# A change to a kernel

A Trainium2 kernel in Tile. Each change is traced through the code before it is run; then its result is given, and at the end why.

## The inputs

From the reference program:

~~~python
D_MODEL = 1024
BATCH = 1
SEQ = 1024
DEPTH = 1
POOL_WINDOWS = (2, 4, 8, 16)
N_POOL_GROUPS = len(POOL_WINDOWS)
POOL_GROUP_DIM = D_MODEL // 8
POOL_W = N_POOL_GROUPS * POOL_GROUP_DIM
FOX_HEADS = 8
FOX_HEAD_DIM = 64
FOX_W = FOX_HEADS * FOX_HEAD_DIM
Q_BLOCK = 128
OFF_POOL = 0
OFF_Q = OFF_POOL + POOL_W
OFF_K = OFF_Q + FOX_W
OFF_V = OFF_K + FOX_W
OFF_F = OFF_V + FOX_W
OFF_GP = OFF_F + FOX_HEADS
OFF_GF = OFF_GP + D_MODEL
IN_W = OFF_GF + D_MODEL
N_MEM = 256
X_HEADS = 4
X_HEAD_DIM = 128
X_W = X_HEADS * X_HEAD_DIM
D_FF = 2816
CONV_WIDTH = 3
RMS_EPS = 1e-6
kernel_name = "hybrid_pool_fox_memxattn_convffn"
_drawn_inputs = setup_inputs
def setup_inputs(seed: int = 0) -> dict:
    key = jax.random.key(seed)
    ks = jax.random.split(key, 32)
    L, D = DEPTH, D_MODEL
    f32 = jnp.float32
    def nrm(k, shape, fan_in):
        return jax.random.normal(k, shape, f32) * (fan_in ** -0.5)
    def gain(k):
        return 1.0 + 0.05 * jax.random.normal(k, (L, D), f32)
    b_forget = (jnp.linspace(1.0, 5.0, FOX_HEADS, dtype=f32)[None, :]
                + 0.1 * jax.random.normal(ks[5], (L, FOX_HEADS), f32))
    return {
        "x": jax.random.normal(ks[0], (BATCH, SEQ, D), f32),
        "mem": jax.random.normal(ks[1], (BATCH, N_MEM, D), f32),
        "mix_pre_g": gain(ks[2]),
        "mix_post_g": gain(ks[3]),
        "w_in": nrm(ks[4], (L, D, IN_W), D),
        "b_forget": b_forget,
        "pool_w": nrm(ks[6], (L, N_POOL_GROUPS, POOL_GROUP_DIM, POOL_GROUP_DIM), POOL_GROUP_DIM),
        "pool_scale": 1.0 + 0.1 * jax.random.normal(ks[7], (L, POOL_W), f32),
        "w_pool_br": nrm(ks[8], (L, POOL_W, D), POOL_W),
        "w_fox_br": nrm(ks[9], (L, FOX_W, D), FOX_W),
        "w_mix_out": nrm(ks[10], (L, D, D), D),
        "xa_pre_g": gain(ks[11]),
        "xa_post_g": gain(ks[12]),
        "mem_g": gain(ks[13]),
        "w_xq": nrm(ks[14], (L, D, X_W), D),
        "w_xkv": nrm(ks[15], (L, D, 2 * X_W), D),
        "w_xo": nrm(ks[16], (L, X_W, D), X_W),
        "ffn_pre_g": gain(ks[17]),
        "ffn_post_g": gain(ks[18]),
        "w_up": nrm(ks[19], (L, D, 2 * D_FF), D),
        "conv_w": nrm(ks[20], (L, CONV_WIDTH, 2 * D_FF), CONV_WIDTH),
        "conv_b": 0.01 * jax.random.normal(ks[21], (L, 2 * D_FF), f32),
        "w_down": nrm(ks[22], (L, D_FF, D), D_FF),
    }
def setup_inputs(seed=0):
    import zlib
    import numpy as np
    out = dict(_drawn_inputs(seed))
    spreads = {}
    factors = {'conv_b': 7.643}
    for name, (base, spread) in spreads.items():
        noise = np.random.default_rng([zlib.crc32(name.encode()), seed]).standard_normal(out[name].shape)
        drawn = base * np.exp(spread * noise) if base else spread * noise
        out[name] = __import__('jax').numpy.asarray(drawn.astype(out[name].dtype))
    for name, factor in factors.items():
        out[name] = (out[name] * factor).astype(out[name].dtype)
    return out
~~~

## The kernel

This version passes the check below. Parts that the changes do not touch are left out, as marked.

~~~python
import math
from contextlib import ExitStack
import concourse.bass as bass
import concourse.tile as tile
from concourse import mybir
from concourse.masks import make_identity
from concourse._compat import with_exitstack
F32 = mybir.dt.float32
F32R = mybir.dt.float32r
BF16 = mybir.dt.bfloat16
AF = mybir.ActivationFunctionType
ALU = mybir.AluOpType
AX = mybir.AxisListType
P = 128
S = 1024
D = 1024
M = 256
NH = 8
DH = 64
XH = 4
FF = 2816
NJ = FF // P
KT = D // P
NT = S // P
EPS = 1e-6
NEG = -1e30
WINDOWS = (2, 4, 8, 16)
VF = 4 * DH + NH
@with_exitstack
def hybrid_kernel(ctx, tc, out, x, xT, g_col, mem, gains, b_forget, w_fm, w_v0, w_v1, pool_w, pool_scale,
                  w_pool_br, w_fox_br, w_mix_out, w_xq, w_xk, w_xv, w_xo, w_up, conv_w, conv_b,
                  w_down):
    nc = tc.nc
    const = ctx.enter_context(tc.tile_pool(name="const", bufs=1))
    sm = ctx.enter_context(tc.tile_pool(name="sm", bufs=16))
    ap = ctx.enter_context(tc.tile_pool(name="ap", bufs=50))
    ps = ctx.enter_context(tc.tile_pool(name="ps", bufs=4, space=bass.MemoryType.PSUM))
    dram = ctx.enter_context(tc.tile_pool(name="dram", bufs=1, space=bass.MemoryType.DRAM))
    mix_post_g, xa_pre_g, xa_post_g, mem_g, ffn_pre_g, ffn_post_g = (
        gains[k] for k in ("mix_post", "xa_pre", "xa_post", "mem", "ffn_pre", "ffn_post"))
    uid = [0]
    def nm(s):
        uid[0] += 1
        return f"{s}_{uid[0]}"
    def slot(shape=(P, 1024), dt=F32, s="a"):
        return ap.tile(list(shape), dt, tag="A", name=nm(s))
    class Features:
        def __init__(self, s="h"):
            self.parts = [slot((P, 2, 512), F32R, s=s) for _ in range(KT // 2)]
        def __getitem__(self, ix):
            return self.parts[ix[1] // 2][:, ix[1] % 2]
        def pair(self, k2, c):
            return self.parts[k2][:, :, c]
    def small(cols=1, s="s"):
        return sm.tile([P, cols], F32, tag=f"s{cols}", name=nm(s))
    wide = [ps.tile([P, 1024], F32, tag=f"w{i}", name=f"wide{i}", bufs=1) for i in range(2)]
    banks = [ps.tile([P, 512], F32, tag=f"b{i}", name=f"bank{i}", bufs=1) for i in range(4)]
    rings = {}
    def ring(**kinds):
        rings.clear()
        for k, ids in kinds.items():
            rings[k] = [list(ids), 0]
    def bank(kind="q"):
        r = rings[kind]
        r[1] += 1
        return banks[r[0][(r[1] - 1) % len(r[0])]]
    wcount = [0]
    def wbank():
        wcount[0] += 1
        return wide[(wcount[0] - 1) % 2]
    def halves(w):
        return [w[:, :512], w[:, 512:]]
    ring(q=(0, 1, 2, 3))
    def f32(a):
        return a.bitcast(F32)
    def split(hi, lo, src):
        nc.scalar.activation(hi, src, AF.Copy)
        nc.vector.tensor_tensor(lo, src, f32(hi), ALU.subtract)
    def column_halves(k2, n):
        return w_mix_out[k2][:, :, n * 512:(n + 1) * 512]
    stream = [w_fm[4 + h] for h in range(NH)] + [w_fm[i] for i in (3, 2, 1, 0)]
    for first, br in ((12, w_pool_br), (20, w_fox_br)):
        for m in range(8):
            stream += [w_fm[first + m], br[m]]
            if first == 20 and m == 5:
                stream += [w_xk[i] for i in range(XH)]
            if first == 20 and m == 6:
                stream += [w_xv[i] for i in range(4)]
    for half in range(2):
        stream += [column_halves(k2, n) for n in range(2) for k2 in range(4)]
    stream += [w_xq[0], w_xq[1]]
    for j in range(NJ):
        stream += [w_up[j], w_up[NJ + j]]
    issued, taken = [], [0]
    def in_order(dma):
        tc.keep_in_program_order(dma)
    class Chunk:
        def __init__(self, pieces, j):
            self.pieces, self.j = pieces, j
        def __getitem__(self, ix):
            c = ix[1]
            return self.pieces[c.start // 512][:, self.j, c.start % 512:(c.stop - 1) % 512 + 1]
    def new_raw():
        return slot(s="wr")
    def issue():
        src = stream[len(issued)]
        cols = 1
        for d in src.shape[1:]:
            cols *= d
        raw = new_raw()
        dst = raw[:, :cols]
        if len(src.shape) == 3:
            dst = dst.rearrange("p (k n) -> p k n", k=src.shape[1])
        dma = nc.sync.dma_start(out=dst, in_=src)
        if len(issued) < 2:
            in_order(dma)
        pieces = [slot((P, 2, 512), F32R, s="w") for _ in range(0, cols, 512)]
        hi, lo = Chunk(pieces, 0), Chunk(pieces, 1)
        for c in range(0, cols, 512):
            split(hi[:, c:c + 512], lo[:, c:c + 512], raw[:, c:c + 512])
        issued.append((hi, lo))
    def wload(ahead=1):
        while len(issued) < min(taken[0] + 1 + ahead, len(stream)):
            issue()
        taken[0] += 1
        return issued[taken[0] - 1]
    def mm3(o, lh, ll, rh, rl, start, stop):
        nc.tensor.matmul(o, lh, rh, start=start, stop=False)
        nc.tensor.matmul(o, lh, rl, start=False, stop=False)
        nc.tensor.matmul(o, ll, rh, start=False, stop=stop)
    ident = const.tile([P, P], F32, name="ident")
    make_identity(nc, ident)
    maskb = const.tile([P, P], F32, name="maskb")
    nc.gpsimd.memset(maskb, 0.0)
    nc.gpsimd.affine_select(out=maskb, in_=maskb, compare_op=ALU.is_ge, fill=NEG, base=0,
                            pattern=[[-1, P]], channel_multiplier=1)
    mhalf = const.tile([P, NT], F32, name="mhalf")
    nc.gpsimd.memset(mhalf, -0.5)
    rcnt = const.tile([P, 16], F32, name="rcnt")
    for t in range(16):
        nc.gpsimd.memset(rcnt[:, t:t + 1], 1.0 / (t + 1))
    zf = const.tile([P, NT, NH], F32, name="zf")
    def gain_tile(g, eng=None):
        t = slot(s="g")
        (eng or nc.gpsimd).dma_start(out=t, in_=g.partition_broadcast(P))
        return t
    def rstd_of(ss):
        ms = small()
        nc.gpsimd.tensor_scalar(ms, ss, 1.0 / D, EPS, ALU.mult, ALU.add)
        r = small()
        nc.gpsimd.tensor_tensor(r, ms, mhalf[:, :1], ALU.pow)
        return r
    def norm_to(h, src, g):
        ss = small()
        nc.scalar.activation(h, src, AF.Square, accum_out=ss)
        r = rstd_of(ss)
        nc.vector.scalar_tensor_tensor(h, src, r, g, ALU.mult, ALU.mult)
    def scale_to(h, src):
        ss = small()
        nc.scalar.activation(h, src, AF.Square, accum_out=ss)
        r = rstd_of(ss)
        nc.scalar.activation(h, src, AF.Copy, scale=r)
    def transpose_pair(pair, dst, k2s=range(KT // 2), gain=None):
        for k2 in k2s:
            b = bank("q").rearrange("p (k t) -> p k t", k=2)
            for kk in range(2):
                for t in range(2):
                    nc.tensor.transpose(b[:, kk, t * P:(t + 1) * P],
                                        pair[t][:, (2 * k2 + kk) * P:(2 * k2 + kk + 1) * P], ident)
            hi, lo = dst(k2)
            if gain is None:
                split(hi, lo, b)
                continue
            for kk in range(2):
                gk = gain[:, 2 * k2 + kk:2 * k2 + kk + 1]
                nc.scalar.activation(hi[:, kk], b[:, kk], AF.Copy, scale=gk)
                nc.vector.scalar_tensor_tensor(lo[:, kk], b[:, kk], gk, f32(hi[:, kk]), ALU.mult, ALU.subtract)
    def feature_major(w, hT, o, halves=(0, 1), nk=KT, off=0):
        wh, wl = w
        for k in range(nk):
            ks = slice((off + k) * P, (off + k + 1) * P)
            st, sp = k == 0, k == nk - 1
            for h in halves:
                nc.tensor.matmul(o[h], wh[:, ks], hT[h][0][:, k], start=st, stop=False)
            for h in halves:
                nc.tensor.matmul(o[h], wh[:, ks], hT[h][1][:, k], start=False, stop=False)
            for h in halves:
                nc.tensor.matmul(o[h], wl[:, ks], hT[h][0][:, k], start=False, stop=sp)
    h1q = [[slot(dt=F32R, s="h") for _ in range(KT)] for _ in range(2)]
    class Tokens:
        def __init__(self, j, hf):
            self.j, self.off = j, hf * 512
        def __getitem__(self, ix):
            k, tt = ix[1], ix[2] if len(ix) > 2 else slice(0, 512)
            return h1q[self.j][k][:, self.off + tt.start:self.off + tt.stop]
    h1 = [[Tokens(j, hf) for j in range(2)] for hf in range(2)]
    g_cols = const.tile([P, 3, KT], F32, name="g_cols")
    gcol = g_cols[:, 0]
    ones = const.tile([P, P], F32, name="ones")
    nc.vector.memset(ones, 1.0)
    xr = [slot(s="x") for _ in range(3)]
# ... lines 202 to 206 left out
    rawv = [[slot((P, 2, n), s="wvr") for c in range(4)] for n in (VF, 256)]
    def load_raw(half, c):
        src = (w_v0, w_v1)[half][c]
        in_order(nc.sync.dma_start(out=rawv[half][c].rearrange("p k n -> p (k n)"), in_=src))
    in_order(nc.sync.dma_start(out=g_cols, in_=g_col))
    six = [h for w in wide for h in halves(w)] + banks[:2]
    for k in range(KT):
        xt = xr[k % 3]
        parts = [slice(0, 256), slice(256, 512), slice(512, S)] if k == 0 else [slice(0, S)]
        for c in parts:
            in_order(nc.sync.dma_start(out=xt[:, c], in_=xT[k][:, c]))
            if k % 2 == 0 and c.start == 0:
                load_raw(0, k // 2)
        gk = gcol[:, k:k + 1]
        for c in parts:
            hi, lo = (h1q[j][k][:, c] for j in range(2))
            nc.scalar.activation(hi, xt[:, c], AF.Copy, scale=gk)
            nc.vector.scalar_tensor_tensor(lo, xt[:, c], gk, f32(hi), ALU.mult, ALU.subtract)
            if k % 2 == 0 and c.start == 0:
                split(wv0[k // 2][0], wv0[k // 2][1], rawv[0][k // 2])
        if k == 0:
            nc.scalar.activation(sqsum, xt, AF.Square)
        else:
            s_ = sq[k % 2]
            nc.scalar.activation(s_, xt, AF.Square)
            nc.vector.tensor_add(sqsum[:, :512], sqsum[:, :512], s_[:, :512])
            nc.gpsimd.tensor_add(sqsum[:, 512:], sqsum[:, 512:], s_[:, 512:])
        wh, wl = (w[:, k % 2] for w in wv0[k // 2])
        for t in range(6):
            hh, tt = h1[t // 4], slice((t % 4) * P, (t % 4 + 1) * P)
            mm3(six[t][:, :VF], hh[0][:, k, tt], hh[1][:, k, tt], wh, wl, k == 0, k == KT - 1)
    for c in range(4):
        load_raw(1, c)
    bf_bc = const.tile([P, NH], F32, name="bf_bc")
    in_order(nc.sync.dma_start(out=bf_bc, in_=b_forget.partition_broadcast(P)))
    psc = const.tile([P, 4], F32, name="psc")
    in_order(nc.sync.dma_start(out=psc, in_=pool_scale))
    cwt = const.tile([P, 3, 2 * NJ], F32, name="cwt")
    in_order(nc.sync.dma_start(out=cwt, in_=conv_w))
    cbt = const.tile([P, 2 * NJ], F32, name="cbt")
    in_order(nc.sync.dma_start(out=cbt, in_=conv_b))
    for c in range(4):
        split(wv1[c][:, 0], wv1[c][:, 1], rawv[1][c])
    b = banks[2]
    for t in range(NT):
        nc.tensor.matmul(b[:, t:t + P], sqsum[:, t * P:(t + 1) * P], ones, start=True, stop=True)
    ms = const.tile([P, NT], F32, name="ms")
    nc.vector.tensor_scalar(ms, b[:, :NT], 1.0 / D, EPS, ALU.mult, ALU.add)
    r1 = const.tile([P, NT], F32, name="r1")
    for c in (slice(0, 2), slice(2, NT)):
        nc.gpsimd.tensor_tensor(r1[:, c], ms[:, c], mhalf[:, c], ALU.pow)
    def v_out(t, half, o):
        r = r1[:, t:t + 1]
        ov = o[:, :256].rearrange("p (h d) -> p h d", d=DH)
        v = vt[half][t // 2][:, t % 2]
        nc.scalar.activation(v[:, :, :DH], ov, AF.Copy, scale=r)
        nc.vector.scalar_tensor_tensor(v[:, :, DH:], ov, r, f32(v[:, :, :DH]), ALU.mult, ALU.subtract)
        if half == 0:
            nc.vector.scalar_tensor_tensor(zf[:, t], o[:, 256:VF], r, bf_bc, ALU.mult, ALU.add)
    def v_products(t, half, o):
        hh, tt = h1[t // 4], slice((t % 4) * P, (t % 4 + 1) * P)
        for k in range(KT):
            wh, wl = ((w[:, k % 2] for w in wv0[k // 2]) if half == 0 else
                      (wv1[k // 2][:, j, k % 2] for j in range(2)))
            n = VF if half == 0 else 256
            mm3(o[:, :n], hh[0][:, k, tt], hh[1][:, k, tt], wh, wl, k == 0, k == KT - 1)
# ... lines 273 to 288 left out
    def tiny(s):
        return sm.tile([P, NT * NH], F32, tag="tiny", name=nm(s), bufs=5)
    zz = zf.rearrange("p t h -> p (t h)")
    e_, s_, q_, d_, s2_ = (tiny(t) for t in ("e", "s", "q", "d", "s2"))
# ... lines 293 to 310 left out
    qksc = const.tile([P, 1], F32, name="qksc")
# ... lines 312 to 321 left out
    crow = dram.tile([4, NH, S], F32, name="crow")
# ... lines 323 to 344 left out
    LEAD = 6
    def project(h):
        j = h % 2
        wh, wl = wload()
# ... lines 349 to 372 left out
        for c0 in range(0, n, 512):
# ... lines 374 to 384 left out
    rd = dram.tile([NH // 2, 2, S], F32, name="rd")
    def normalise(hp_, sums):
        r = sm.tile([P, 2 * NT], F32, tag="rs", name=nm("rs"), bufs=2)
        nc.vector.reciprocal(r, sums.rearrange("p a t -> p (a t)"))
        b = bank("m")
        nc.tensor.transpose(b[:2 * NT, :P], r, ident)
        rt = sm.tile([2 * NT, P], F32, tag="rt", name=nm("rt"), bufs=1)
        nc.vector.tensor_copy(rt, b[:2 * NT, :P])
        nc.gpsimd.dma_start(out=rd[hp_].rearrange("a (t p) -> (a t) p", p=P), in_=rt)
        rb = slot(s="rb")
        for a in range(2):
            nc.gpsimd.dma_start(out=rb[a * DH:(a + 1) * DH], in_=rd[hp_, a].partition_broadcast(DH))
        nc.vector.tensor_mul(o_raw[hp_], o_raw[hp_], rb)
    def step(gen, n):
        for _ in range(n):
            next(gen, None)
# ... lines 401 to 403 left out
        wh, wl = wload()
# ... lines 405 to 419 left out
    tiles = [(h, i) for h in range(NH) for i in range(NT)]
    rows, row_sums = {}, {}
    def ahead(n):
        if n < len(tiles):
            h, i = tiles[n]
            if h % 2 == 0 and i == 0:
                row_sums[h // 2] = sm.tile([P, 2, NT], F32, tag="sums", name=nm("sums"), bufs=2)
            rows[n] = softmax_rows(h, i, row_sums[h // 2][:, h % 2, i:i + 1])
    ahead(0)
    for h in range(NH):
        if h % 2 == 0:
            o_raw[h // 2] = slot(s="o")
        for c in range(4):
# ... lines 433 to 462 left out
            t64 = sm.tile([DH, 256], F32, tag="t64", name=nm("t64"), bufs=2)
# ... lines 464 to 479 left out
        bufs = [slot(s="ws") for _ in range(min(gi + 1, 2))]
# ... lines 481 to 494 left out
    def mix_group(gi, pld):
        ph, pl = pld
        gs = slice(gi * P, (gi + 1) * P)
        for hf in range(2):
            c = slice(hf * 512, (hf + 1) * 512)
            b = bank()
            mm3(b, pwh[:, gs], pwl[:, gs], ph[:, c], pl[:, c], True, True)
            nc.scalar.activation(mixed[gi][0][:, c], b, AF.Copy, scale=psc[:, gi:gi + 1])
            nc.vector.scalar_tensor_tensor(mixed[gi][1][:, c], b, psc[:, gi:gi + 1], f32(mixed[gi][0][:, c]),
                                           ALU.mult, ALU.subtract)
    t1 = [slot(s="t1") for _ in range(8)]
    def gate():
        w = wload()
        og = wbank()
        feature_major(w, h1, halves(og))
        sg = slot(s="sg")
        nc.vector.tensor_mul(sg, og, r1b)
        nc.scalar.activation(sg, sg, AF.Sigmoid)
        return sg
    def branch(m, sg, src, combine):
        br = wload()
        ob = [bank("q"), bank("q")]
        for k in range(4):
            ks = slice(k * P, (k + 1) * P)
            for hf in range(2):
                c = slice(hf * 512, (hf + 1) * 512)
                mm3(ob[hf], br[0][:, ks], br[1][:, ks], src[k][0][:, c], src[k][1][:, c], k == 0, k == 3)
        for hf in range(2):
            combine(m, slice(hf * 512, (hf + 1) * 512), sg, ob[hf])
    def put(m, c, sg, b):
        nc.vector.tensor_mul(t1[m][:, c], b, sg[:, c])
    def add(m, c, sg, b):
        nc.vector.tensor_mul(sg[:, c], b, sg[:, c])
        nc.vector.tensor_add(t1[m][:, c], t1[m][:, c], sg[:, c])
# ... lines 529 to 545 left out
        hi, lo = slot((P, S), F32R, s="oh"), slot((P, S), F32R, s="ol")
        split(hi, lo, o_raw[j])
        ofox.append((hi, lo))
    def memory_keys():
        for h in range(XH):
            w = wload()
            if h % 2 == 0:
                b = halves(wbank())
            for k in range(KT):
                ks = slice(k * P, (k + 1) * P)
                mh, ml = (mT[k // 4][j][:, k % 4] for j in range(2))
                mm3(b[h % 2][:, :M], w[0][:, ks], w[1][:, ks], mh, ml, k == 0, k == KT - 1)
            if h % 2:
                for a in range(2):
                    split(kx[0][:, h - 1 + a], kx[1][:, h - 1 + a], b[a][:, :M])
    def memory_values():
        b = [bank("q"), bank("q")]
        for c in range(4):
            w = wload()
            for t in range(2):
                for kk in range(2):
                    k = 2 * c + kk
                    mh, ml = (mT[k // 4][j][:, k % 4, t * P:(t + 1) * P] for j in range(2))
                    ns = slice(kk * 512, (kk + 1) * 512)
                    mm3(b[t], mh, ml, w[0][:, ns], w[1][:, ns], k == 0, k == KT - 1)
        for t in range(2):
            split(vx[0][:, t], vx[1][:, t], b[t])
    for m in range(8):
# ... lines 574 to 578 left out
        if m == 6:
            msr = [slot((P, 2, 512), F32R, s="ms") for _ in range(2)]
            for k in range(2):
                split(msr[k][:, 0], msr[k][:, 1], t1[k][:, :512])
            vx = [slot((P, 2, 512), F32R, s="vx") for _ in range(2)]
            memory_values()
        if m == 2:
# ... lines 586 to 588 left out
            for t in range(2):
# ... lines 590 to 592 left out
                norm_to(hm, mt, gm)
                mn.append(hm)
        if m == 4:
            transpose_pair(mn, lambda k2: tuple(mT[k2 // 2][j][:, 2 * (k2 % 2):2 * (k2 % 2) + 2, :]
                                                for j in range(2)))
    x1d = dram.tile([S, D], F32, name="x1d")
    x2d = dram.tile([S, D], F32, name="x2d")
    def post_norm_add(yg, ss, xt):
        r = rstd_of(ss)
        nc.vector.scalar_tensor_tensor(xt, yg, r, xt, ALU.mult, ALU.add)
    def sum2(s2):
        s1 = small()
        nc.gpsimd.tensor_add(s1, s2[:, 0:1], s2[:, 1:2])
        return s1
    g_post, g_pre = gain_tile(mix_post_g), gain_tile(xa_pre_g)
    h2 = [(Features(), Features()) for _ in range(2)]
    def mix_out_products(half, between=()):
        c = slice(half * 512, (half + 1) * 512)
        ys = [slot(s="y") for _ in range(4)]
        s2s = [small(2, s="ss") for _ in range(4)]
        between = list(between)
        for n in range(2):
            acc = [h for w in wide for h in halves(w)] if n == 0 else banks
            for k2 in range(KT // 2):
                wh, wl = wload()
                for kk in range(2):
                    k = 2 * k2 + kk
                    msp = msr[k % 2]
                    if (half, n, k) not in ((0, 0, 0), (0, 0, 1)):
                        with tc.high_priority():
                            split(msp[:, 0], msp[:, 1], t1[k][:, c])
                    ns = slice(kk * 512, (kk + 1) * 512)
                    for t in range(4):
                        tt = slice(t * P, (t + 1) * P)
                        mm3(acc[t], msp[:, 0, tt], msp[:, 1, tt], wh[:, ns], wl[:, ns], k == 0, k == KT - 1)
                    if k > 2 and between:
                        between.pop(0)()
            for t in range(4):
                ns = slice(n * 512, (n + 1) * 512)
                nc.scalar.activation(junk, acc[t], AF.Square, accum_out=s2s[t][:, n:n + 1])
                nc.vector.tensor_mul(ys[t][:, ns], acc[t], g_post[:, ns])
        return ys, s2s
    def mix_out_norms(half, ys, s2s):
        for t in range(4):
            tg = half * 4 + t
            xt = xts[tg]
            post_norm_add(ys[t], sum2(s2s[t]), xt)
            nc.gpsimd.dma_start(out=x1d[tg * P:(tg + 1) * P, :], in_=xt)
            norm_to(ys[t], xt, g_pre)
    def h2_part(half, ys, t, k2s):
        transpose_pair((ys[t], ys[t + 1]),
                       lambda k2: tuple(h2[half][j].pair(k2, slice(t * P, (t + 2) * P)) for j in range(2)), k2s)
    junk = slot((P, 512), s="junk")
    xts = []
    def residuals(half):
        for tg in range(half * 4, half * 4 + 4):
            xts.append(slot(s="xr"))
            nc.gpsimd.dma_start(out=xts[-1], in_=x[tg * P:(tg + 1) * P, :])
    residuals(0)
    y0 = mix_out_products(0)
    mix_out_norms(0, *y0)
    parts = [lambda t=t, k2=k2: h2_part(0, y0[0], t, (k2, k2 + 1)) for t in (0, 2) for k2 in (0, 2)]
    ring(q=(0, 1, 2, 3))
    y1 = mix_out_products(1, parts)
    residuals(1)
    mix_out_norms(1, *y1)
# ... lines 659 to 661 left out
    for h in (2, 3):
        wq.append((slot(dt=F32R, s="wqh"), slot(dt=F32R, s="wql")))
        raw = new_raw()
        nc.sync.dma_start(out=raw, in_=w_xq[h])
        split(*wq[h], raw)
    def xqueries(hf):
        for h in range(XH):
            o = wbank()[:, :512]
            for k in range(KT):
                ks = slice(k * P, (k + 1) * P)
                mm3(o, wq[h][0][:, ks], wq[h][1][:, ks], h2[hf][0][:, k], h2[hf][1][:, k], k == 0, k == KT - 1)
                if k < KT - 1:
                    yield
            nc.scalar.activation(xq[hf][h][:, 0], o, AF.Copy, scale=scale)
            nc.vector.scalar_tensor_tensor(xq[hf][h][:, 1], o, scale, f32(xq[hf][h][:, 0]),
                                           ALU.mult, ALU.subtract)
            yield
    step(xqueries(0), 99)
    ring(q=(0, 1, 2, 3))
    for t in (0, 2):
        h2_part(1, y1[0], t, range(4))
    woh, wol = ([slot(dt=F32R, s=s) for _ in range(4)] for s in ("woh", "wol"))
    for k in range(4):
        raw = new_raw()
        nc.sync.dma_start(out=raw, in_=w_xo[k * P:(k + 1) * P, :])
        split(woh[k], wol[k], raw)
    g_post = gain_tile(xa_post_g)
    ring(s=(0, 1), t=(2,), a=(3,), q=(0, 1))
    pxr = [slot((P, 2, 2, M), s="px") for _ in range(2)]
    pxn = [0]
    def xscores(pair, t):
        half, tt = t // 4, slice((t % 4) * P, (t % 4 + 1) * P)
        px = pxr[pxn[0] // 2 % 2][:, pxn[0] % 2]
        pxn[0] += 1
        mx, sums, r = small(2), small(2), small(2)
        b = bank("s").rearrange("p (h m) -> p h m", h=2)
        for a in range(2):
            h = 2 * pair + a
            mm3(b[:, a], xq[half][h][:, 0, tt], xq[half][h][:, 1, tt], kx[0][:, h], kx[1][:, h], True, True)
        nc.vector.tensor_reduce(mx, b, AX.X, ALU.max, negate=True)
        for a in range(2):
# ... lines 703 to 707 left out
    def xtranspose(t, px, pT):
        qc = slice((t % 2) * P, (t % 2 + 1) * P)
        b = bank("t").rearrange("p (h m t) -> p h m t", h=2, m=2)
        for a in range(2):
            for mt in range(2):
                nc.tensor.transpose(b[:, a, mt], px[:, a, mt * P:(mt + 1) * P], ident)
        split(pT[0][:, :, :, qc], pT[1][:, :, :, qc], b)
    def xvalues(pair, pT):
        ox = slot((P, 2, 2, 256), F32R, s="ox")
        b = bank("a").rearrange("p (a t) -> p a t", a=2)
        for a in range(2):
            h = 2 * pair + a
            hs = slice(h * P, (h + 1) * P)
            for mt in range(2):
                mm3(b[:, a], vx[0][:, mt, hs], vx[1][:, mt, hs], pT[0][:, a, mt], pT[1][:, a, mt], mt == 0, mt == 1)
        split(ox[:, 0], ox[:, 1], b)
        return ox
    yrs = {}
    def xout(q4, ox):
        xr2 = [slot(s="xr") for _ in range(2)]
        yrs[q4] = [slot(s="y") for _ in range(2)]
        for t in range(2):
            tg = 2 * q4 + t
            nc.gpsimd.dma_start(out=xr2[t], in_=x1d[tg * P:(tg + 1) * P, :])
        for t in range(2):
            tt = slice(t * P, (t + 1) * P)
            tg = 2 * q4 + t
            xt, y = xr2[t], yrs[q4][t]
            b = wbank()
            for k in range(XH):
                for n in range(2):
                    ns = slice(n * 512, (n + 1) * 512)
                    o = ox[k // 2]
                    mm3(b[:, ns], o[:, 0, k % 2, tt], o[:, 1, k % 2, tt], woh[k][:, ns], wol[k][:, ns],
                        k == 0, k == 3)
                if k < XH - 1:
                    yield
            ss = small()
            nc.scalar.activation(y, b, AF.Square, accum_out=ss)
            nc.vector.tensor_mul(y, b, g_post)
            post_norm_add(y, ss, xt)
            nc.gpsimd.dma_start(out=x2d[tg * P:(tg + 1) * P, :], in_=xt)
            scale_to(y, xt)
            yield
    h3 = []
    def xtrans(q4, k2s=range(4)):
        if len(h3) <= q4 // 2:
            h3.append((Features(), Features()))
        c0 = (q4 % 2) * 256
        transpose_pair(yrs[q4], lambda k2: tuple(h3[q4 // 2][j].pair(k2, slice(c0, c0 + 256))
                                                 for j in range(2)), k2s, g_cols[:, 2])
    def xattend(q4, fill):
        pT = [[slot((P, 2, 2, 256), F32R, s="pT") for _ in range(2)] for _ in range(2)]
        t0 = 2 * q4
        px = [xscores(0, t0), xscores(0, t0 + 1)]
        fill(0)
        px += [xscores(1, t0), xscores(1, t0 + 1)]
        fill(1)
        xtranspose(t0, px[0], pT[0])
        fill(2)
        xtranspose(t0 + 1, px[1], pT[0])
        fill(3)
        xtranspose(t0, px[2], pT[1])
        ox = [xvalues(0, pT[0])]
        fill(4)
        xtranspose(t0 + 1, px[3], pT[1])
        fill(5)
        ox.append(xvalues(1, pT[1]))
        return ox
    filler = xqueries(1)
    ox = xattend(0, lambda i: step(filler, 5))
    step(filler, 99)
    for q4 in range(4):
        units = xout(q4, ox)
        if q4 < 3:
            ox = xattend(q4 + 1, lambda i: step(units, 1))
        else:
            step(units, 6)
        if 0 < q4:
            xtrans(q4 - 1, (0, 1))
        step(units, 1)
        if 0 < q4:
# ... lines 790 to 794 left out
    def conv(dst, o, m, hf, zt):
        w0, w1, w2 = (cwt[:, i, m:m + 1] for i in range(3))
        b, d = o[hf], dst[:, hf * 512:(hf + 1) * 512]
        nc.scalar.activation(d, b, AF.Identity, bias=cbt[:, m:m + 1], scale=w2)
        nc.vector.scalar_tensor_tensor(d[:, 1:], b[:, :511], w1, d[:, 1:], ALU.mult, ALU.add)
        nc.vector.scalar_tensor_tensor(d[:, 2:], b[:, :510], w0, d[:, 2:], ALU.mult, ALU.add)
        if hf == 0:
            nc.vector.tensor_copy(zt, b[:, 510:512])
        else:
            nc.vector.scalar_tensor_tensor(d[:, 0:1], zt[:, 1:2], w1, d[:, 0:1], ALU.mult, ALU.add)
            nc.vector.scalar_tensor_tensor(d[:, 0:2], zt, w0, d[:, 0:2], ALU.mult, ALU.add)
    def conv_wide(dst, b, m):
        w0, w1, w2 = (cwt[:, i, m:m + 1] for i in range(3))
        nc.scalar.activation(dst, b, AF.Identity, bias=cbt[:, m:m + 1], scale=w2)
        nc.vector.scalar_tensor_tensor(dst[:, 1:], b[:, :S - 1], w1, dst[:, 1:], ALU.mult, ALU.add)
        nc.vector.scalar_tensor_tensor(dst[:, 2:], b[:, :S - 2], w0, dst[:, 2:], ALU.mult, ALU.add)
    for j in range(NJ):
        gt, ut = cg[j % 2], act[j]
# ... lines 813 to 817 left out
        if j == 0:
            for hf in range(2):
                feature_major(wg, h3, halves(og), (hf,))
                feature_major(wu, h3, ou, (hf,))
                if hf == 0:
                    xtrans(3)
                conv(ut, ou, NJ + j, hf, zt)
            conv_wide(gt, og, j)
        else:
            feature_major(wg, h3, halves(og))
            conv_wide(gt, og, j)
            feature_major(wu, h3, ou)
            for hf in range(2):
                conv(ut, ou, NJ + j, hf, zt)
        nc.scalar.activation(gt, gt, AF.Gelu_apprx_tanh)
        nc.vector.tensor_mul(ut, ut, gt)
    def residual(tg):
        xt = slot(s="xr")
        nc.gpsimd.dma_start(out=xt, in_=x2d[tg * P:(tg + 1) * P, :])
        return xt
    NK, LAST = NJ // 2, 4
    PRODUCTS = ("p1", "p5", "p6", "p3", "p7", "p2", "p4")
    steps = [(p, k) for p in PRODUCTS for k in range(NK)]
    raws, operands = {}, {}
    sums_a, sums_b = [], []
    NEEDS = {"p1": ((0, 0),), "p5": ((0, 1), (0, 0)), "p6": ((1, 1),), "p3": ((1, 1),),
             "p7": ((1, 1), (0, 1)), "p2": ((1, 0),), "p4": ((1, 0),)}
    def load(i):
        p, k = steps[i]
        if k % 2:
            return
        n = min(2, NK - k)
        for q in NEEDS[p]:
            r = slot((P, 2, 512), s="wd")
            r0 = (q[0] * NK + k) * P
            nc.sync.dma_start(out=r[:, :n], in_=w_down[r0:r0 + n * P, q[1] * 512:(q[1] + 1) * 512]
                              .rearrange("(k p) n -> p k n", p=P))
            for kk in range(n):
                raws[p, k + kk, q] = r[:, kk]
    def quarter(a, b, k):
        return act[b * NK + k][:, a * 512:(a + 1) * 512]
    def prepare(i):
        p, k = steps[i]
        w = [raws.pop((p, k, q)) for q in NEEDS[p]]
        a11, a12, a21, a22 = (quarter(i, j, k) for i in range(2) for j in range(2))
        if p == "p5" and k % 2 == 0:
            sums_a.append(slot((P, 2, 512), s="sa"))
            sums_b.append(slot((P, 2, 512), s="sb"))
        if p != "p1":
            s_, t_ = sums_a[k // 2][:, k % 2], sums_b[k // 2][:, k % 2]
        if p == "p1":
            a, b = a11, w[0]
        elif p == "p5":
            nc.gpsimd.tensor_tensor(s_, a21, a22, ALU.add)
            nc.vector.tensor_tensor(t_, w[0], w[1], ALU.subtract)
            a, b = s_, t_
        elif p == "p6":
            nc.gpsimd.tensor_tensor(s_, s_, a11, ALU.subtract)
            nc.vector.tensor_tensor(t_, w[0], t_, ALU.subtract)
            a, b = s_, t_
        elif p == "p3":
            nc.gpsimd.tensor_tensor(s_, a12, s_, ALU.subtract)
            a, b = s_, w[0]
        elif p == "p7":
            nc.gpsimd.tensor_tensor(s_, a11, a21, ALU.subtract)
            nc.vector.tensor_tensor(w[0], w[0], w[1], ALU.subtract)
            a, b = s_, w[0]
        elif p == "p2":
            a, b = a12, w[0]
        else:
            nc.vector.tensor_tensor(t_, w[0], t_, ALU.subtract)
            a, b = a22, t_
        o = [slot((P, 2, 512), F32R, s=s) for s in ("oa", "ob")]
        split(o[0][:, 0], o[0][:, 1], a)
        split(o[1][:, 0], o[1][:, 1], b)
        operands[i] = o
    accs = {"x": [h for w in wide for h in halves(w)], "y": banks}
    def products(i, ts=range(4)):
        p, k = steps[i]
        x = p in ("p1", "p6", "p7", "p4")
        oa, ob = operands[i]
        for t in ts:
            tt, o = slice(t * P, (t + 1) * P), accs["x" if x else "y"][t]
            for n, (l, r) in enumerate(((0, 0), (0, 1), (1, 0))):
                nc.tensor.matmul(o, oa[:, l, tt], ob[:, r], start=n == k == 0 and p in ("p1", "p5", "p2"),
                                 stop=n == 2 and k == NK - 1, skip_group_check=True)
    ys, s2s, e2, xts = [None] * NT, [None] * NT, [], {}
    def half_done(tg, n):
        ns = slice(n * 512, (n + 1) * 512)
        nc.scalar.activation(junk, ys[tg][:, ns], AF.Square, accum_out=s2s[tg][:, n:n + 1])
        nc.vector.tensor_mul(ys[tg][:, ns], ys[tg][:, ns], g_post[:, ns])
    def after(p):
        for t in range(4):
            x, y = accs["x"][t], accs["y"][t]
            left, right = slice(0, 512), slice(512, 1024)
            if p == "p1":
                ys[t], s2s[t] = slot(s="y"), small(2, s="ss")
                nc.scalar.activation(ys[t][:, left], x, AF.Copy)
            elif p == "p5":
                if t % 2 == 0:
                    e2.append(slot((P, 2, 512), s="e"))
                nc.scalar.activation(e2[t // 2][:, t % 2], y, AF.Copy)
            elif p == "p6":
                nc.scalar.activation(ys[t][:, right], x, AF.Copy)
            elif p == "p3":
                nc.vector.tensor_add(ys[t][:, right], ys[t][:, right], y)
                half_done(t, 1)
            elif p == "p7":
                ys[4 + t], s2s[4 + t] = slot(s="y"), small(2, s="ss")
                nc.vector.tensor_add(ys[4 + t][:, right], e2[t // 2][:, t % 2], x)
                half_done(4 + t, 1)
            elif p == "p2":
                nc.vector.tensor_add(ys[t][:, left], ys[t][:, left], y)
                half_done(t, 0)
    def finish(tg):
        xt = xts[tg]
        if tg < NT - 1:
            post_norm_add(ys[tg], sum2(s2s[tg]), xt)
            nc.gpsimd.dma_start(out=out[tg * P:(tg + 1) * P, :], in_=xt)
            return
        r = rstd_of(sum2(s2s[tg]))
        for n, eng in enumerate((nc.sync, nc.scalar)):
            ns = slice(n * 512, (n + 1) * 512)
            nc.vector.scalar_tensor_tensor(xt[:, ns], ys[tg][:, ns], r, xt[:, ns], ALU.mult, ALU.add)
            eng.dma_start(out=out[tg * P:(tg + 1) * P, ns], in_=xt[:, ns])
    AHEAD = 2
    tail = len(steps) - LAST
    for i in range(0, 2 * AHEAD):
        load(i)
    for i in range(AHEAD):
        prepare(i)
    for i in range(len(steps)):
        p, k = steps[i]
        if i + 2 * AHEAD < len(steps):
            load(i + 2 * AHEAD)
        if i + AHEAD < len(steps):
            prepare(i + AHEAD)
        if i == NK:
            g_post, junk = gain_tile(ffn_post_g), slot((P, 512), s="junk")
        if p == "p2" and k < 4:
            xts[k] = residual(k)
        if p == "p4" and k < 4:
            xts[4 + k] = residual(4 + k)
        if i < tail:
            products(i)
            operands.pop(i)
        if k == NK - 1 and p != "p4":
            after(p)
        if p == "p4" and k < 4:
            finish(k)
    for t in range(4):
        for i in range(tail, len(steps)):
            products(i, (t,))
        nc.scalar.activation(junk, accs["x"][t], AF.Square, accum_out=s2s[4 + t][:, 0:1])
        nc.vector.tensor_mul(ys[4 + t][:, :512], accs["x"][t], g_post[:, :512])
        finish(4 + t)
def _chunks(w, cols):
    import numpy as np
    K = w.shape[0]
    w = w.reshape(K // P, P, w.shape[1] // P, P).transpose(2, 1, 0, 3)
    return np.ascontiguousarray(w.reshape(w.shape[0], P, K))
def kernel(**inputs):
# ... lines 980 to 990 left out
    def rows2(w):
        n = w.shape[1]
        return np.ascontiguousarray(w.reshape(4, 2, P, n).transpose(0, 2, 1, 3).reshape(4, P, 2 * n))
# ... lines 994 to 1017 left out
    for n, v in arrays.items():
        v = np.ascontiguousarray(v)
        feeds["in_" + n] = v
        args[n] = nc.dram_tensor("in_" + n, v.shape, F32, kind="ExternalInput").ap()
    out = nc.dram_tensor("out", (S, D), F32, kind="ExternalOutput").ap()
# ... lines 1023 to 1031 left out
~~~

## The check

Each version is built for the chip and then run in the instruction-level simulator with its race detector on. The run must end, and the outputs must be finite and agree with the reference within bounds. A version can fail by a data race, a semaphore race, a deadlock, NaN or inf, wrong values, a read of memory that it has not written, or a refusal by the build. The simulator fills memory that was never written with NaN and refuses most reads of bytes that still belong to an earlier tile. Tile gives a tile its slot at its first write; tiles of one tag take their slots in the order in which the code first writes them, while other ready work may be reordered; a deadlock over slots is found when the kernel is built.

## Change 1, to the kernel above

~~~diff
--- before.py
+++ after.py
@@ -33,7 +33,10 @@
     nc = tc.nc
     const = ctx.enter_context(tc.tile_pool(name="const", bufs=1))
     sm = ctx.enter_context(tc.tile_pool(name="sm", bufs=16))
-    ap = ctx.enter_context(tc.tile_pool(name="ap", bufs=50))
+    ap = ctx.enter_context(tc.tile_pool(name="ap", bufs=28))
+    front = ctx.enter_context(ExitStack())
+    hp = front.enter_context(tc.tile_pool(name="hp", bufs=4, side="right"))
+    wp = front.enter_context(tc.tile_pool(name="wp", bufs=2, side="right"))
     ps = ctx.enter_context(tc.tile_pool(name="ps", bufs=4, space=bass.MemoryType.PSUM))
     dram = ctx.enter_context(tc.tile_pool(name="dram", bufs=1, space=bass.MemoryType.DRAM))
     mix_post_g, xa_pre_g, xa_post_g, mem_g, ffn_pre_g, ffn_post_g = (
@@ -44,13 +47,8 @@
         return f"{s}_{uid[0]}"
     def slot(shape=(P, 1024), dt=F32, s="a"):
         return ap.tile(list(shape), dt, tag="A", name=nm(s))
-    class Features:
-        def __init__(self, s="h"):
-            self.parts = [slot((P, 2, 512), F32R, s=s) for _ in range(KT // 2)]
-        def __getitem__(self, ix):
-            return self.parts[ix[1] // 2][:, ix[1] % 2]
-        def pair(self, k2, c):
-            return self.parts[k2][:, :, c]
+    def hslot(s="h"):
+        return hp.tile([P, KT, 512], F32R, tag="H", name=nm(s))
     def small(cols=1, s="s"):
         return sm.tile([P, cols], F32, tag=f"s{cols}", name=nm(s))
     wide = [ps.tile([P, 1024], F32, tag=f"w{i}", name=f"wide{i}", bufs=1) for i in range(2)]
@@ -95,13 +93,13 @@
     def in_order(dma):
         tc.keep_in_program_order(dma)
     class Chunk:
-        def __init__(self, pieces, j):
-            self.pieces, self.j = pieces, j
+        def __init__(self, tag, cols):
+            self.pieces = [wp.tile([P, 512], F32R, tag=tag, name=nm(tag), bufs=4) for _ in range(0, cols, 512)]
         def __getitem__(self, ix):
             c = ix[1]
-            return self.pieces[c.start // 512][:, self.j, c.start % 512:(c.stop - 1) % 512 + 1]
+            return self.pieces[c.start // 512][:, c.start % 512:(c.stop - 1) % 512 + 1]
     def new_raw():
-        return slot(s="wr")
+        return wp.tile([P, 1024], F32, tag="wr", name=nm("wr"))
     def issue():
         src = stream[len(issued)]
         cols = 1
@@ -114,8 +112,7 @@
         dma = nc.sync.dma_start(out=dst, in_=src)
         if len(issued) < 2:
             in_order(dma)
-        pieces = [slot((P, 2, 512), F32R, s="w") for _ in range(0, cols, 512)]
-        hi, lo = Chunk(pieces, 0), Chunk(pieces, 1)
+        hi, lo = Chunk("wh", cols), Chunk("wl", cols)
         for c in range(0, cols, 512):
             split(hi[:, c:c + 512], lo[:, c:c + 512], raw[:, c:c + 512])
         issued.append((hi, lo))
@@ -186,13 +183,14 @@
                 nc.tensor.matmul(o[h], wh[:, ks], hT[h][1][:, k], start=False, stop=False)
             for h in halves:
                 nc.tensor.matmul(o[h], wl[:, ks], hT[h][0][:, k], start=False, stop=sp)
-    h1q = [[slot(dt=F32R, s="h") for _ in range(KT)] for _ in range(2)]
+    h1q = [[hslot().rearrange("p k n -> p (k n)").rearrange("p (k n) -> p k n", k=4) for _ in range(2)]
+           for _ in range(2)]
     class Tokens:
         def __init__(self, j, hf):
             self.j, self.off = j, hf * 512
         def __getitem__(self, ix):
             k, tt = ix[1], ix[2] if len(ix) > 2 else slice(0, 512)
-            return h1q[self.j][k][:, self.off + tt.start:self.off + tt.stop]
+            return h1q[k // 4][self.j][:, k % 4, self.off + tt.start:self.off + tt.stop]
     h1 = [[Tokens(j, hf) for j in range(2)] for hf in range(2)]
     g_cols = const.tile([P, 3, KT], F32, name="g_cols")
     gcol = g_cols[:, 0]
@@ -219,7 +217,7 @@
                 load_raw(0, k // 2)
         gk = gcol[:, k:k + 1]
         for c in parts:
-            hi, lo = (h1q[j][k][:, c] for j in range(2))
+            hi, lo = (h1q[k // 4][j][:, k % 4, c] for j in range(2))
             nc.scalar.activation(hi, xt[:, c], AF.Copy, scale=gk)
             nc.vector.scalar_tensor_tensor(lo, xt[:, c], gk, f32(hi), ALU.mult, ALU.subtract)
             if k % 2 == 0 and c.start == 0:
@@ -605,7 +603,7 @@
         nc.gpsimd.tensor_add(s1, s2[:, 0:1], s2[:, 1:2])
         return s1
     g_post, g_pre = gain_tile(mix_post_g), gain_tile(xa_pre_g)
-    h2 = [(Features(), Features()) for _ in range(2)]
+    h2 = [(hslot(), hslot()) for _ in range(2)]
     def mix_out_products(half, between=()):
         c = slice(half * 512, (half + 1) * 512)
         ys = [slot(s="y") for _ in range(4)]
@@ -641,7 +639,7 @@
             norm_to(ys[t], xt, g_pre)
     def h2_part(half, ys, t, k2s):
         transpose_pair((ys[t], ys[t + 1]),
-                       lambda k2: tuple(h2[half][j].pair(k2, slice(t * P, (t + 2) * P)) for j in range(2)), k2s)
+                       lambda k2: tuple(h2[half][j][:, 2 * k2:2 * k2 + 2, t * P:(t + 2) * P] for j in range(2)), k2s)
     junk = slot((P, 512), s="junk")
     xts = []
     def residuals(half):
@@ -680,11 +678,12 @@
     ring(q=(0, 1, 2, 3))
     for t in (0, 2):
         h2_part(1, y1[0], t, range(4))
-    woh, wol = ([slot(dt=F32R, s=s) for _ in range(4)] for s in ("woh", "wol"))
+    woh, wol = hslot("woh"), hslot("wol")
+    wohv, wolv = (w.rearrange("p k n -> p (k n)").rearrange("p (k n) -> p k n", k=4) for w in (woh, wol))
     for k in range(4):
         raw = new_raw()
         nc.sync.dma_start(out=raw, in_=w_xo[k * P:(k + 1) * P, :])
-        split(woh[k], wol[k], raw)
+        split(wohv[:, k], wolv[:, k], raw)
     g_post = gain_tile(xa_post_g)
     ring(s=(0, 1), t=(2,), a=(3,), q=(0, 1))
     pxr = [slot((P, 2, 2, M), s="px") for _ in range(2)]
@@ -738,7 +737,7 @@
                 for n in range(2):
                     ns = slice(n * 512, (n + 1) * 512)
                     o = ox[k // 2]
-                    mm3(b[:, ns], o[:, 0, k % 2, tt], o[:, 1, k % 2, tt], woh[k][:, ns], wol[k][:, ns],
+                    mm3(b[:, ns], o[:, 0, k % 2, tt], o[:, 1, k % 2, tt], wohv[:, k, ns], wolv[:, k, ns],
                         k == 0, k == 3)
                 if k < XH - 1:
                     yield
@@ -752,9 +751,9 @@
     h3 = []
     def xtrans(q4, k2s=range(4)):
         if len(h3) <= q4 // 2:
-            h3.append((Features(), Features()))
+            h3.append((hslot(), hslot()))
         c0 = (q4 % 2) * 256
-        transpose_pair(yrs[q4], lambda k2: tuple(h3[q4 // 2][j].pair(k2, slice(c0, c0 + 256))
+        transpose_pair(yrs[q4], lambda k2: tuple(h3[q4 // 2][j][:, 2 * k2:2 * k2 + 2, c0:c0 + 256]
                                                  for j in range(2)), k2s, g_cols[:, 2])
     def xattend(q4, fill):
         pT = [[slot((P, 2, 2, 256), F32R, s="pT") for _ in range(2)] for _ in range(2)]
@@ -831,6 +830,10 @@
                 conv(ut, ou, NJ + j, hf, zt)
         nc.scalar.activation(gt, gt, AF.Gelu_apprx_tanh)
         nc.vector.tensor_mul(ut, ut, gt)
+    front.close()
+    dp = ctx.enter_context(tc.tile_pool(name="dp", bufs=6, side="right", reuse_waits="tile"))
+    def dslot(tag, dt=F32, bufs=None):
+        return dp.tile([P, 2, 512], dt, tag=tag, name=nm(tag), bufs=bufs)
     def residual(tg):
         xt = slot(s="xr")
         nc.gpsimd.dma_start(out=xt, in_=x2d[tg * P:(tg + 1) * P, :])
@@ -840,15 +843,15 @@
     steps = [(p, k) for p in PRODUCTS for k in range(NK)]
     raws, operands = {}, {}
     sums_a, sums_b = [], []
-    NEEDS = {"p1": ((0, 0),), "p5": ((0, 1), (0, 0)), "p6": ((1, 1),), "p3": ((1, 1),),
-             "p7": ((1, 1), (0, 1)), "p2": ((1, 0),), "p4": ((1, 0),)}
+    NEEDS = {"p1": ((0, 0), (0, 1)), "p5": ((1, 1),), "p6": (), "p3": ((1, 1),),
+             "p7": ((1, 1), (0, 1)), "p2": ((1, 0),), "p4": ()}
     def load(i):
         p, k = steps[i]
         if k % 2:
             return
         n = min(2, NK - k)
         for q in NEEDS[p]:
-            r = slot((P, 2, 512), s="wd")
+            r = dslot("wd", bufs=4)
             r0 = (q[0] * NK + k) * P
             nc.sync.dma_start(out=r[:, :n], in_=w_down[r0:r0 + n * P, q[1] * 512:(q[1] + 1) * 512]
                               .rearrange("(k p) n -> p k n", p=P))
@@ -858,39 +861,32 @@
         return act[b * NK + k][:, a * 512:(a + 1) * 512]
     def prepare(i):
         p, k = steps[i]
-        w = [raws.pop((p, k, q)) for q in NEEDS[p]]
+        w = [raws.pop((p, k, q)) for q in NEEDS[p]] or [None]
         a11, a12, a21, a22 = (quarter(i, j, k) for i in range(2) for j in range(2))
-        if p == "p5" and k % 2 == 0:
-            sums_a.append(slot((P, 2, 512), s="sa"))
-            sums_b.append(slot((P, 2, 512), s="sb"))
-        if p != "p1":
-            s_, t_ = sums_a[k // 2][:, k % 2], sums_b[k // 2][:, k % 2]
-        if p == "p1":
-            a, b = a11, w[0]
-        elif p == "p5":
-            nc.gpsimd.tensor_tensor(s_, a21, a22, ALU.add)
-            nc.vector.tensor_tensor(t_, w[0], w[1], ALU.subtract)
-            a, b = s_, t_
-        elif p == "p6":
-            nc.gpsimd.tensor_tensor(s_, s_, a11, ALU.subtract)
-            nc.vector.tensor_tensor(t_, w[0], t_, ALU.subtract)
-            a, b = s_, t_
-        elif p == "p3":
-            nc.gpsimd.tensor_tensor(s_, a12, s_, ALU.subtract)
-            a, b = s_, w[0]
-        elif p == "p7":
-            nc.gpsimd.tensor_tensor(s_, a11, a21, ALU.subtract)
+        if p == "p1" and k % 2 == 0:
+            sums_a.append(dslot("sa"))
+            sums_b.append(dslot("sb"))
+        s_, t_ = sums_a[k // 2][:, k % 2], sums_b[k // 2][:, k % 2]
+        if p == "p7":
             nc.vector.tensor_tensor(w[0], w[0], w[1], ALU.subtract)
-            a, b = s_, w[0]
-        elif p == "p2":
-            a, b = a12, w[0]
-        else:
-            nc.vector.tensor_tensor(t_, w[0], t_, ALU.subtract)
-            a, b = a22, t_
-        o = [slot((P, 2, 512), F32R, s=s) for s in ("oa", "ob")]
+        a, b = {"p1": (a11, w[0]), "p5": (s_, t_), "p6": (s_, t_), "p3": (s_, w[0]),
+                "p7": (s_, w[0]), "p2": (a12, w[0]), "p4": (a22, t_)}[p]
+        o = [dslot("o", F32R) for _ in range(2)]
         split(o[0][:, 0], o[0][:, 1], a)
         split(o[1][:, 0], o[1][:, 1], b)
         operands[i] = o
+        if p == "p1":
+            nc.vector.tensor_tensor(s_, a21, a22, ALU.add)
+            nc.vector.tensor_tensor(t_, w[1], w[0], ALU.subtract)
+        elif p == "p5":
+            nc.vector.tensor_tensor(s_, s_, a11, ALU.subtract)
+            nc.vector.tensor_tensor(t_, w[0], t_, ALU.subtract)
+        elif p == "p6":
+            nc.vector.tensor_tensor(s_, a12, s_, ALU.subtract)
+        elif p == "p3":
+            nc.vector.tensor_tensor(s_, a11, a21, ALU.subtract)
+        elif p == "p2":
+            nc.vector.tensor_tensor(t_, w[0], t_, ALU.subtract)
     accs = {"x": [h for w in wide for h in halves(w)], "y": banks}
     def products(i, ts=range(4)):
         p, k = steps[i]
@@ -921,14 +917,11 @@
                 nc.scalar.activation(ys[t][:, right], x, AF.Copy)
             elif p == "p3":
                 nc.vector.tensor_add(ys[t][:, right], ys[t][:, right], y)
-                half_done(t, 1)
             elif p == "p7":
                 ys[4 + t], s2s[4 + t] = slot(s="y"), small(2, s="ss")
                 nc.vector.tensor_add(ys[4 + t][:, right], e2[t // 2][:, t % 2], x)
-                half_done(4 + t, 1)
             elif p == "p2":
                 nc.vector.tensor_add(ys[t][:, left], ys[t][:, left], y)
-                half_done(t, 0)
     def finish(tg):
         xt = xts[tg]
         if tg < NT - 1:
@@ -952,8 +945,12 @@
             load(i + 2 * AHEAD)
         if i + AHEAD < len(steps):
             prepare(i + AHEAD)
-        if i == NK:
+        if p == "p2" and k == 0:
             g_post, junk = gain_tile(ffn_post_g), slot((P, 512), s="junk")
+        if p == "p2" and 2 <= k < 10:
+            half_done(k - 2, 1)
+        if p == "p4" and k < 4:
+            half_done(k, 0)
         if p == "p2" and k < 4:
             xts[k] = residual(k)
         if p == "p4" and k < 4:
~~~

### Trace

1. Hunks in order.
- `ap` drops from 50 to 28 slots of 4 KiB (tag "A"). New pools under `front`: `hp` (bufs 4) and `wp` (bufs 2).
- `Features` gives way to `hslot`: `[P, 8, 512]` F32R, 16 KiB, tag "H".
- `Chunk` owns `[P, 512]` pieces, tags "wh"/"wl", bufs 4; `new_raw` uses tag "wr".
- `h1q` becomes 2×2 H tiles viewed `[P, 4, 1024]`, indexed `[k // 4][j][:, k % 4]`.
- `h2`, `woh`, `wol`, `h3` become H tiles; `h2_part`, `xout`, `xtrans` are re-indexed.
- `front.close()`, then pool `dp` (bufs 6, 4 KiB tiles; tags "wd" with bufs 4, "sa", "sb", "o").
- `NEEDS` and `prepare`: running sums move one product earlier, to VectorE, after the splits.
- `half_done` leaves `after`; it, `g_post` and `junk` move into p2/p4.

2. Space. Before: 50×4 = 200 KiB. Front phase: `ap` 112, `hp` 64, `wr` 8, `wh` 8, `wl` 8, total 200 KiB. Back phase: `ap` 112 plus `dp` (4+6+6+6)×4 = 88, total 200 KiB. Both peaks equal the old pool exactly, given that `dp` takes the space `front` frees; how `side` does that, the Trainium skill does not say.

3. Indices. `h1q[1][j][:, 1]` holds k=5, written and read under the same index. `h2[half][j][:, 2*k2:2*k2+2, t*P:(t+2)*P]` is `[P, 2, 256]`, the shape of `b` in `transpose_pair`; t=0,2 and k2=0..3 cover the tile. `wohv[:, k, ns]` lies within the `[P,1024]` row split at k. Every read finds its writer.

4. Does tag H cycle with 4 slots? First-write order: h1 ×4, h2[0] ×2, h2[1] ×2, woh, wol, h3[0] ×2, h3[1] ×2.
- h2 needs h1 freed; the last printed reader is `gate()`, earlier.
- woh/wol need h2[0] freed: `step(xqueries(0), 99)` precedes them.
- h3[0] (`xtrans(0, (0, 1))` at q4=1) needs h2[1] freed: `step(filler, 99)` drains it before the loop.
- h3[1] is first written by `xtrans(2, (0, 1))` at q4=3 and needs woh, wol freed. `xout` yields 4 times per t. `step(units, 6)` runs t=0 (4 yields) and t=1, k=0,1. The matmuls for k=2 (next `step(units, 1)`) and k=3 still read `wohv` and come later in code than `xtrans(2, (0, 1))`.
- The evacuations into h3[1] wait for those matmuls. The transposes need no H slot: k2=0,1 take banks 0 and 1 from `q=(0, 1)`, and the xout matmuls write `wbank()`, independent of both. Lines 790 to 794 are left out; if further transposes precede k=3 in code, they wait on banks 0/1, but Tile may move the ready k=3 matmuls ahead, since they first-write no H tile. No cycle shows in the printed lines.

5. Tags wh/wl/wr. A 1024-column weight has 2 pieces per tag, so two weights are live at once. The FFN at j=0 reads `wg` and `wu` in both halves: 4 pieces, fits; the prefetch waits and no printed reader depends on it. `wq[0]`, `wq[1]` (lines 659 to 661 left out) hold 4 pieces until `xqueries(1)` ends; the `w_xq`/`w_xo` raws need "wr" slots, each freed by its own split. The woh split waits only on `xqueries(0)`, so that chain moves.

6. Tag A with 28 slots. In the first phase h1 (16 slots) and the weights left A, 22 slots' worth of budget went with them. Counts there depend on lines left out. FFN: 22 `act` plus 2 `cg` = 24 of 28.
Down phase: `act[k]` (a11, a21) is last read at `prepare(p3, k)`; `act[11+k]` at `prepare(p4, k)`. `after(p1)` adds 4 ys: 26. `after(p5)` adds 2 e2: 28, exactly full; `cg`, `g_post`, `yrs`, `xr2` have no later readers. p3 frees 11: 17. `after(p7)` adds 4, e2 leaves, then `g_post`, `junk`, 8 xts: 11+8+2+8 = 29 at the worst count, but `prepare` runs 2 ahead and frees `act[11..]` one per step, so xts[4] at p4 k=0 finds 25 − 3 live. The move of `gain_tile` to p2 is what holds the count at 28.

7. Algebra, with B quarters from `(q[0]*NK+k, q[1])`.
- p1: A11·B11; then s=A21+A22 (S1), t=`w[1] - w[0]`=B12−B11 (T1).
- p5: splits S1, T1; then s=S1−A11 (S2), t=B22−T1 (T2).
- p6: splits S2, T2; then s=A12−S2 (S4).
- p3: S4·B22; then s=A11−A21 (S3).
- p7: `w[0]`=B22−B12; S3 times it.
- p2: A12·B21; then t=B21−T2.
- p4: A22·(B21−T2).
Each pair equals the pair the old code split. Updates follow the splits in program order on the same tile, a dependency Tile tracks. `or [None]` keeps the dict literal valid for p6 and p4, which do not select `w[0]`. For k=10, only `[:, 0]` of sums tile 5 and `r[:, :1]` are touched.

8. Slots in `dp`. "sa", "sb": k=0,2,…,10 gives 6 tiles each, bufs 6. "wd": `load(0)` and `load(2)` take 2 each, 4 slots; `load(4)` waits for `prepare(0)` and `prepare(1)`, both earlier in code. p7 repeats this pattern; at the p1/p5 edge `load(10)` and `load(11)` need readers prepared at steps 6 to 9, which depend on no later load. "o": 2 per step, 3 steps live; `prepare(i+2)` needs `products(i-1)`, earlier.

9. The tail of "o". `tail` = 77−4 = 73. Steps 73..76 are all prepared in the main loop: 8 tiles against 6 slots. `prepare(76)` needs step 73's tiles freed, which takes `products(73, (t,))` for t=0..3. Code order is t=0: 73,74,75,76, then t=1. The t=0 matmuls of step 76 wait for `prepare(76)`. The matmuls 73..75 for t=1,2,3 write other accumulators (`accs["x"][t]`) and read ready operands. t=1 writes `wide[0][:, 512:]`, another bank of the tile, and does not overlap t=0's bytes. No new tile is first-written by them, so they can be reordered ahead; step 73 then frees and `prepare(76)` proceeds. Per accumulator the order 73..76 stays. A cycle arises only if TensorE were held to code order, which the stated rule does not do.

10. `half_done`. p2 k=2..9 gives tg 0..7, right half: written by `after(p3)` and `after(p7)`, both earlier; `g_post` is the new one from k=0. p4 k<4: `half_done(k, 0)` follows `after(p2)` and precedes `finish(k)` in the same trip. `s2s` columns are all written before `sum2`; tg 4..7 column 0 comes in the tail loop.

11. Weighing. Values, shapes and space close. The remaining risk is a slot deadlock at build: tag A full at 28 in step 6 and unseen in earlier phases, the H handoff in step 4, and 8 "o" tiles on 6 slots in step 9. The riskiest is `prepare(76)`, closed by `products(i, (t,))` writing separate accumulators per t, so that step 73's readers can run first. The forecast is a pass, with deadlock the main alternative.

Verdict before the run: it passes the check (chance of passing: 57 in 100).

### Result

The version deadlocked.

~~~text
DeadlockException: Deadlock detected!
Tile o_1336_11671 (needed by I-11673, InstActivation from kernel.py::75) is waiting for a slot of tag 'o' of pool 'dp' (bufs=6); all of that tag's slots are held by o_1330_11629, o_1331_11630, o_1332_11647, o_1333_11648, o_1334_11665, o_1335_11666.
If the tiles on a line above must be live at the same time, raise bufs= for their tag or give some of them another tag.
  line 1024, in kernel: with tile.TileContext(nc) as tc:
~~~

## Trying a fix

Step 9 names this cycle and wrongly dismisses it: `o_1330` to `o_1335` are the operands of steps 73 to 75, and `o_1336` is step 76's first, against `bufs=6`. The held-back tail must fit six tiles; two more slots would add 8 KiB.

~~~diff
--- before.py
+++ after.py
@@ -839,5 +839,5 @@
         nc.gpsimd.dma_start(out=xt, in_=x2d[tg * P:(tg + 1) * P, :])
         return xt
-    NK, LAST = NJ // 2, 4
+    NK, LAST = NJ // 2, 3
     PRODUCTS = ("p1", "p5", "p6", "p3", "p7", "p2", "p4")
     steps = [(p, k) for p in PRODUCTS for k in range(NK)]
~~~

With `LAST` at 3, `tail` is 74, so step 73 is multiplied in the main loop before `prepare(76)`. Steps 74 to 76 hold six `o` tiles, exactly the pool's count, and no operand is first written after them. Space and sums stay as they were; accumulation order per bank is unchanged. The remaining risk is a fault hidden by the build failure, such as a race where `dp` takes over the space of `front`. A pass is the likelier outcome. Chance of passing: 87 in 100.

The patched version passed the check.

The run confirms that the build no longer runs out of "o" slots and that the simulator's outputs agree with the reference; the patched version was not run on a chip. The patch cures the fault. It gives up holding back step 73, so three steps instead of four are left for the accumulator-by-accumulator tail. The tail's tiles could perhaps come from tag "A" instead, where `act` tiles are leaving.

## Why change 1 failed

Rule: a loop that visits several steps for each accumulator in turn, with their operands prepared once before it, keeps in code order the operands of all of them live until its last pass, and their tag should have a slot for each. It follows from the nest `for t in range(4):` around `products(i, (t,))`, with the build's refusal as evidence. Before the change these operands came from tag "A" with its 50 slots, which protected the same loop.

On a chip. The build stops while the instructions are being ordered, so no program exists and nothing reaches a chip.

The trace in hindsight. Step 9 counted correctly, "8 tiles against 6 slots", and then dismissed the cycle: "No new tile is first-written by them, so they can be reordered ahead". It took "may be reordered" as a guarantee that the builder would lift the t=1 to t=3 matmuls of step 73 over the stalled t=0 matmuls of step 76. No printed line grants that.

The loop nest showed the danger before the run: `t` is outside and `i` inside, so in code order step 73's last reader follows the first use of step 76. Step 11 repeated the error.

Step 4 used the same hoisting argument only for transposes that may stand in the lines left out. In the printed lines the writes into `h3[1]` that wait for an "H" slot are evacuations on ScalarE and VectorE. The "H" and "A" handoffs are unaltered in the patched version, which passed the check, so neither was a deadlock for the build.

To carry over. When tiles move from a large shared tag to a tag with few `bufs`, count the live tiles in code order at every loop whose nesting differs, such as a tail that revisits several steps per output tile. If that count exceeds `bufs`, and the readers that would free a slot stand in code behind an instruction of their own engine that waits for the new tile, treat a deadlock as a real risk instead of relying on the scheduler to hoist later matmuls. The count alone does not decide: `h3[1]` is first written before the last printed readers of `woh` and `wol`, with four "H" slots, and that version passed.
